# Sliding-window attention block with sinks, gating and two RMS norms

A Trainium2 kernel in Tile, and a series of changes to it. Each change is traced through the code, then its result is given.

The kernel multiplies each projection tile as float32r high and low halves, accumulating in four `ps_m` banks, with the row norm applied afterwards through `rbc`. `evacuate` turns each tile into keys and values, queries or a gate. `at` and `tick` spread the attention stages `scores`, `turn` and `attend` between weight chunks, at eight ticks per projection tile after the first four, while `keep_in_program_order` fixes the order of matmuls and transposes. Gated outputs go to `gT` in DRAM and return through `load_g` for the output projection, which adds the residual and applies the final norm. Tiles share slots by tag, and recorded accesses order every write, read and slot reuse.

## The reference

~~~python
import jax, jax.numpy as jnp
from jax import lax
import numpy as np
D_MODEL = 4096
BATCH = 1
SEQ = 512
DEPTH = 1
N_MIXERS = 2
HEAD_DIM = 64
N_Q_HEADS = D_MODEL // HEAD_DIM
N_KV_HEADS = N_Q_HEADS // 8
GROUP = N_Q_HEADS // N_KV_HEADS
ATTN_INNER = N_Q_HEADS * HEAD_DIM
KV_DIM = N_KV_HEADS * HEAD_DIM
ATTN_IN_COLS = 2 * ATTN_INNER + 2 * KV_DIM
WINDOW = 128
BLOCK = 128
CONV_INNER = D_MODEL
CONV_WIDTH = 31
CONV_IN_COLS = 3 * CONV_INNER
N_ATTN_LAYERS = (DEPTH + N_MIXERS - 1) // N_MIXERS
N_CONV_LAYERS = DEPTH // N_MIXERS
EPS = 1e-5
kernel_name = "hybrid_swa_sink_conformer_conv"
def rms_norm(x, g):
    xf = x.astype(jnp.float32)
    xf = xf * lax.rsqrt(jnp.mean(xf * xf, axis=-1, keepdims=True) + EPS)
    return (xf * g.astype(jnp.float32)).astype(x.dtype)
def layer_norm(x, g, b):
    xf = x.astype(jnp.float32)
    mu = jnp.mean(xf, axis=-1, keepdims=True)
    var = jnp.mean(jnp.square(xf - mu), axis=-1, keepdims=True)
    y = (xf - mu) * lax.rsqrt(var + EPS) * g.astype(jnp.float32) + b.astype(jnp.float32)
    return y.astype(x.dtype)
def banded_sink_attention(q, k, v, sinks):
    B, S = q.shape[0], q.shape[1]
    nb = S // BLOCK
    qb = q.reshape(B, nb, BLOCK, N_KV_HEADS, GROUP, HEAD_DIM)
    kb = k.reshape(B, nb, BLOCK, N_KV_HEADS, HEAD_DIM)
    vb = v.reshape(B, nb, BLOCK, N_KV_HEADS, HEAD_DIM)
    kk = jnp.concatenate([jnp.concatenate([jnp.zeros_like(kb[:, :1]), kb[:, :-1]], axis=1), kb], axis=2)
    vv = jnp.concatenate([jnp.concatenate([jnp.zeros_like(vb[:, :1]), vb[:, :-1]], axis=1), vb], axis=2)
    scale = HEAD_DIM ** -0.5
    s = jnp.einsum('bnqkgd,bnskd->bnkgqs', qb, kk).astype(jnp.float32) * scale
    qi = jnp.arange(BLOCK)[:, None]
    kj = jnp.arange(2 * BLOCK)[None, :]
    diff = BLOCK + qi - kj
    band = (diff >= 0) & (diff < WINDOW)
    valid_prev = (jnp.arange(nb)[:, None, None] > 0) | (kj >= BLOCK)[None]
    mask = band[None] & valid_prev
    s = jnp.where(mask[None, :, None, None], s, -jnp.inf)
    sink = sinks.astype(jnp.float32).reshape(N_KV_HEADS, GROUP)[None, None, :, :, None, None]
    m = jnp.maximum(jnp.max(s, axis=-1, keepdims=True), sink)
    e = jnp.exp(s - m)
    p = e / (jnp.sum(e, axis=-1, keepdims=True) + jnp.exp(sink - m))
    o = jnp.einsum('bnkgqs,bnskd->bnqkgd', p.astype(v.dtype), vv)
    return o.reshape(B, S, ATTN_INNER)
def attention_mixer(h, w_in, b_in, sinks, w_out, b_out):
    B, S, _ = h.shape
    proj = h @ w_in + b_in
    q, k, v, z = jnp.split(proj, [ATTN_INNER, ATTN_INNER + KV_DIM, ATTN_INNER + 2 * KV_DIM], axis=-1)
    q = q.reshape(B, S, N_Q_HEADS, HEAD_DIM)
    k = k.reshape(B, S, N_KV_HEADS, HEAD_DIM)
    v = v.reshape(B, S, N_KV_HEADS, HEAD_DIM)
    o = banded_sink_attention(q, k, v, sinks)
    return (o * jax.nn.silu(z)) @ w_out + b_out
def conformer_conv_mixer(h, w_in, b_in, dw_w, dw_b, ln_g, ln_b, w_out, b_out):
    proj = h @ w_in + b_in
    a, g, z = jnp.split(proj, 3, axis=-1)
    u = a * jax.nn.sigmoid(g)
    u = lax.conv_general_dilated(
        u, dw_w[:, None, :].astype(u.dtype), window_strides=(1,),
        padding=[(CONV_WIDTH - 1, 0)], dimension_numbers=('NWC', 'WIO', 'NWC'),
        feature_group_count=CONV_INNER) + dw_b
    u = jax.nn.silu(layer_norm(u, ln_g, ln_b))
    return (u * jax.nn.silu(z)) @ w_out + b_out
def setup_inputs(seed: int = 0) -> dict:
    key = jax.random.key(seed)
    ks = jax.random.split(key, 18)
    nrm = jax.random.normal
    NA, NC = N_ATTN_LAYERS, N_CONV_LAYERS
    return {
        "x": nrm(ks[0], (BATCH, SEQ, D_MODEL), jnp.float32),
        "norm_g": 1.0 + 0.01 * nrm(ks[1], (DEPTH, D_MODEL), jnp.float32),
        "attn_w_in": nrm(ks[2], (NA, D_MODEL, ATTN_IN_COLS), jnp.float32) * D_MODEL ** -0.5,
        "attn_b_in": 0.01 * nrm(ks[3], (NA, ATTN_IN_COLS), jnp.float32),
        "attn_sinks": 0.5 * nrm(ks[4], (NA, N_Q_HEADS), jnp.float32),
        "attn_w_out": nrm(ks[5], (NA, ATTN_INNER, D_MODEL), jnp.float32) * ATTN_INNER ** -0.5,
        "attn_b_out": 0.01 * nrm(ks[6], (NA, D_MODEL), jnp.float32),
        "conv_w_in": nrm(ks[7], (NC, D_MODEL, CONV_IN_COLS), jnp.float32) * D_MODEL ** -0.5,
        "conv_b_in": 0.01 * nrm(ks[8], (NC, CONV_IN_COLS), jnp.float32),
        "conv_dw_w": nrm(ks[9], (NC, CONV_WIDTH, CONV_INNER), jnp.float32) * CONV_WIDTH ** -0.5,
        "conv_dw_b": 0.01 * nrm(ks[10], (NC, CONV_INNER), jnp.float32),
        "conv_ln_g": 1.0 + 0.01 * nrm(ks[11], (NC, CONV_INNER), jnp.float32),
        "conv_ln_b": 0.01 * nrm(ks[12], (NC, CONV_INNER), jnp.float32),
        "conv_w_out": nrm(ks[13], (NC, CONV_INNER, D_MODEL), jnp.float32) * CONV_INNER ** -0.5,
        "conv_b_out": 0.01 * nrm(ks[14], (NC, D_MODEL), jnp.float32),
        "final_g": 1.0 + 0.01 * nrm(ks[15], (D_MODEL,), jnp.float32),
    }
def reference(x, norm_g, attn_w_in, attn_b_in, attn_sinks, attn_w_out, attn_b_out,
              conv_w_in, conv_b_in, conv_dw_w, conv_dw_b, conv_ln_g, conv_ln_b,
              conv_w_out, conv_b_out, final_g):
    for i in range(DEPTH):
        h = rms_norm(x, norm_g[i])
        j = i // N_MIXERS
        if i % N_MIXERS == 0:
            x = x + attention_mixer(h, attn_w_in[j], attn_b_in[j], attn_sinks[j],
                                    attn_w_out[j], attn_b_out[j])
        else:
            x = x + conformer_conv_mixer(h, conv_w_in[j], conv_b_in[j], conv_dw_w[j], conv_dw_b[j],
                                         conv_ln_g[j], conv_ln_b[j], conv_w_out[j], conv_b_out[j])
    return rms_norm(x, final_g)
_drawn_inputs = setup_inputs
def setup_inputs(seed=0):
    import zlib
    import numpy as np
    out = dict(_drawn_inputs(seed))
    spreads = {}
    factors = {'norm_g': 8.0,
     'attn_b_in': 8.0,
     'attn_sinks': 64.0,
     'attn_b_out': 200.0,
     'final_g': 180.856}
    for name, (base, spread) in spreads.items():
        noise = np.random.default_rng([zlib.crc32(name.encode()), seed]).standard_normal(out[name].shape)
        drawn = base * np.exp(spread * noise) if base else spread * noise
        out[name] = __import__('jax').numpy.asarray(drawn.astype(out[name].dtype))
    for name, factor in factors.items():
        out[name] = (out[name] * factor).astype(out[name].dtype)
    return out
~~~

## The kernel

This version passes the check below.

~~~python
from contextlib import ExitStack
import concourse.bass as bass
import concourse.tile as tile
from concourse import mybir
from concourse.masks import make_identity
from concourse._compat import with_exitstack
F32 = mybir.dt.float32
F32R = mybir.dt.float32r
I32 = mybir.dt.int32
AF = mybir.ActivationFunctionType
ALU = mybir.AluOpType
AX = mybir.AxisListType
P = 128
D = 4096
S = 512
HD = 64
NH = 64
NG = 8
KT = D // P
NB = S // P
KC = 4
NC = KT // KC
TPG = 9
NT = NG * TPG
QH = P // 2
TILES = ("kv", "q0", "q1", "z0", "q2", "z1", "q3", "z2", "z3")
CW = 512
NCC = D // CW
EPS = 1e-5
SCALE = HD ** -0.5
BIG = -3.0e38
RAW = 6
WB = 4
HOLD = 16
@with_exitstack
def hybrid_block_kernel(
    ctx: ExitStack,
    tc: tile.TileContext,
    x: bass.AP,
    xT: bass.AP,
    norm_g: bass.AP,
    w_in: bass.AP,
    b_in: bass.AP,
    sinks: bass.AP,
    w_out: bass.AP,
    b_out: bass.AP,
    final_g: bass.AP,
    out: bass.AP,
):
    nc = tc.nc
    PS = bass.MemoryType.PSUM
    const = ctx.enter_context(tc.tile_pool(name="const", bufs=1))
    ps_m = ctx.enter_context(tc.tile_pool(name="ps_m", bufs=4, space=PS))
    wpool = ctx.enter_context(tc.tile_pool(name="wpool", bufs=1))
    xg = ctx.enter_context(tc.tile_pool(name="xg", bufs=1))
    small = ctx.enter_context(tc.tile_pool(name="small", bufs=1))
    dram = ctx.enter_context(tc.tile_pool(name="dram", bufs=1, space=bass.MemoryType.DRAM))
    ident = const.tile([P, P], F32, name="ident")
    make_identity(nc, ident)
    mask = const.tile([P, 2, QH], F32, name="mask")
    nc.gpsimd.memset(mask, 1.0)
    for h in range(2):
        rows = mask[h * QH:(h + 1) * QH]
        nc.gpsimd.affine_select(
            out=rows, in_=rows, pattern=[[0, 2], [-1, QH]], compare_op=ALU.is_ge,
            fill=0.0, base=0, channel_multiplier=1,
        )
    one = const.tile([P, 1], F32, name="one")
    nc.vector.memset(one, 0.0)
    nc.scalar.activation(one, one, AF.Exp)
    gcol = const.tile([P, KT], F32, name="gcol")
    nc.sync.dma_start(gcol, norm_g)
    bcol = const.tile([P, NT], F32, name="bcol")
    nc.gpsimd.dma_start(bcol, b_in)
    sink = const.tile([P, NH // 2], F32, name="sink")
    for h in range(2):
        nc.gpsimd.dma_start(
            sink[h * QH:(h + 1) * QH], sinks[h:h + 1].broadcast_to([QH, NH // 2])
        )
    nsink = const.tile([P, NH // 2], F32, name="nsink")
    nc.vector.tensor_scalar_mul(nsink, sink, -1.0)
    nbcol = const.tile([P, NT], F32, name="nbcol")
    nc.vector.tensor_scalar_mul(nbcol, bcol, -1.0)
    rbc = const.tile([P, S], F32, name="rbc")
    def mm(*a, **k):
        tc.keep_in_program_order(nc.tensor.matmul(*a, **k))
    def tr(*a, **k):
        tc.keep_in_program_order(nc.tensor.transpose(*a, **k))
    clock = [0, 0, 0]
    due = []
    def at(slot, fn):
        clock[2] += 1
        due.append((slot, clock[2], fn))
    def tick():
        clock[0] += 1
        for item in sorted(d for d in due if d[0] <= clock[0]):
            due.remove(item)
            item[2]()
    gT = dram.tile([KT, P, S], F32, name="gT")
    def split(src, hi, lo):
        nc.scalar.copy(hi, src)
        nc.vector.tensor_tensor(lo, src, hi.bitcast(F32), op=ALU.subtract)
    def rsqrt(v, y, n):
        a = small.tile([P, n], F32, name="rs_a", tag="rs_a", bufs=2)
        nc.scalar.activation(a, v, AF.Sqrt)
        nc.vector.reciprocal(y, a)
        nc.vector.tensor_tensor(a, y, y, op=ALU.mult)
        nc.vector.tensor_tensor(a, a, v, op=ALU.mult)
        nc.vector.tensor_scalar(a, a, -0.5, 1.5, op0=ALU.mult, op1=ALU.add)
        nc.vector.tensor_tensor(y, y, a, op=ALU.mult)
    def load_w(src):
        raw = wpool.tile([P, CW], F32, name="raw", tag="raw", bufs=RAW)
        nc.sync.dma_start(raw, src)
        hi = wpool.tile([P, CW], F32R, name="whi", tag="whi", bufs=WB)
        lo = wpool.tile([P, CW], F32R, name="wlo", tag="wlo", bufs=WB)
        split(raw, hi, lo)
        return hi, lo
    HS = S // 2
    KG = 8
    gs = {}
    def load_g(half, i):
        kc, j = divmod(2 * i, KG)
        if j == 0:
            gs[half, kc] = (
                xg.tile([P, KG, HS], F32R, name=f"gh{half}_{kc}", tag="hi", bufs=8),
                xg.tile([P, KG, HS], F32R, name=f"gl{half}_{kc}", tag="lo", bufs=8),
            )
        gh, gl = gs[half, kc]
        raw = wpool.tile([P, 2, HS], F32, name="graw", tag="raw", bufs=RAW)
        kt = 2 * i
        nc.sync.dma_start(
            raw, gT[kt:kt + 2, :, half * HS:(half + 1) * HS].rearrange("k p s -> p k s")
        )
        split(raw, gh[:, j:j + 2, :], gl[:, j:j + 2, :])
    def mm_out(half, cc, beside=None):
        acc = [ps_m.tile([P, CW], F32, name="acc") for _ in range(2)]
        for kt in range(KT):
            for fn in (beside or {}).get(kt, ()):
                fn()
            wh, wl = load_w(w_out[cc, kt])
            for tb in range(2):
                mm_block(acc[tb], half, kt, tb, wh, wl)
        return acc
    def mm_block(acc, half, kt, tb, wh, wl):
        ts = slice(tb * P, (tb + 1) * P)
        h, l = (t[:, kt % KG, ts] for t in gs[half, kt // KG])
        mm(acc, h, wh, start=(kt == 0), stop=False)
        mm(acc, h, wl, start=False, stop=False)
        mm(acc, l, wh, start=False, stop=(kt == KT - 1))
    with ExitStack() as ph:
        att = ph.enter_context(tc.tile_pool(name="att", bufs=1))
        ps_s = ph.enter_context(tc.tile_pool(name="ps_s", bufs=2, space=PS))
        ps_t = ph.enter_context(tc.tile_pool(name="ps_t", bufs=1, space=PS))
        ps_o = ph.enter_context(tc.tile_pool(name="ps_o", bufs=1, space=PS))
        xh = [None] * NC
        xl = [None] * NC
        def load_x(kc):
            xh[kc] = xg.tile([P, KC, S], F32R, name=f"xh{kc}", tag="hi", bufs=8)
            xl[kc] = xg.tile([P, KC, S], F32R, name=f"xl{kc}", tag="lo", bufs=8)
            for j in range(KC):
                kt = kc * KC + j
                raw = wpool.tile([P, S], F32, name="xraw", tag="raw", bufs=RAW)
                nc.sync.dma_start(raw, xT[kt])
                nc.scalar.activation(xh[kc][:, j, :], raw, AF.Copy, scale=gcol[:, kt:kt + 1])
                nc.vector.scalar_tensor_tensor(
                    xl[kc][:, j, :], raw, gcol[:, kt:kt + 1], xh[kc][:, j, :].bitcast(F32),
                    op0=ALU.mult, op1=ALU.subtract,
                )
        def mm_chunk(acc, t, kc):
            wh, wl = load_w(w_in[t, kc])
            for j in range(KC):
                h, l = wh[:, j * P:(j + 1) * P], wl[:, j * P:(j + 1) * P]
                xhj, xlj = xh[kc][:, j, :], xl[kc][:, j, :]
                mm(acc, h, xhj, start=(kc == 0 and j == 0), stop=False)
                mm(acc, h, xlj, start=False, stop=False)
                mm(acc, l, xhj, start=False, stop=(kc == NC - 1 and j == KC - 1))
        def scaled(acc, tag="tmp"):
            t = att.tile([P, S], F32, name=tag, tag=tag, bufs=2)
            nc.vector.tensor_tensor(t, acc, rbc, op=ALU.mult)
            return t
        ssq = small.tile([P, NB, NC], F32, name="ssq")
        def squares(b, c):
            W = D // NC
            xr = att.tile([P, W], F32, name="xr", tag="tmp", bufs=2)
            nc.gpsimd.dma_start(xr, x[b * P:(b + 1) * P, c * W:(c + 1) * W])
            nc.scalar.activation(xr, xr, AF.Square, accum_out=ssq[:, b, c:c + 1])
        def norm_row():
            v = small.tile([P, NB], F32, name="v4")
            nc.vector.tensor_reduce(v, ssq, axis=AX.X, op=ALU.add)
            nc.vector.tensor_scalar(v, v, 1.0 / D, EPS, op0=ALU.mult, op1=ALU.add)
            r = small.tile([P, NB], F32, name="r4")
            rsqrt(v, r, NB)
            pr = ps_t.tile([P, S], F32, name="pr", tag="pt")
            for b in range(NB):
                rb = att.tile([P, 2, P], F32, name="rb", tag="prob", bufs=3)[:, 0]
                nc.vector.tensor_copy(rb, r[:, b:b + 1].to_broadcast([P, P]))
                mm(pr[:, b * P:(b + 1) * P], rb, ident, start=True, stop=True)
            nc.vector.tensor_copy(rbc, pr)
        NW = S // QH + 1
        def kv_tile(g, acc):
            t = g * TPG
            b = bcol[:, t:t + 1]
            tmp = scaled(acc)
            kh = att.tile([P, S], F32R, name="kh", tag="kh", bufs=1)
            kl = att.tile([P, S], F32R, name="kl", tag="kl", bufs=1)
            nc.scalar.activation(kh[0:HD], tmp[0:HD], AF.Identity, bias=b[0:HD])
            nc.vector.scalar_tensor_tensor(
                kl[0:HD], tmp[0:HD], b[0:HD], kh[0:HD].bitcast(F32), op0=ALU.add, op1=ALU.subtract
            )
            nc.scalar.copy(kh[HD:P], kh[0:HD].bitcast(F32))
            nc.vector.tensor_copy(kl[HD:P], kl[0:HD].bitcast(F32))
            vT = att.tile([P, QH + S + QH], F32, name="vT", tag="vT", bufs=1)
            nc.gpsimd.memset(vT[HD:P, 0:QH], 0.0)
            nc.gpsimd.memset(vT[HD:P, QH + S:], 0.0)
            nc.scalar.activation(vT[HD:P, QH:QH + S], tmp[HD:P], AF.Identity, bias=b[HD:P])
            vv = att.tile([P, NW, 2, HD], F32R, name="vv", tag="vv", bufs=1)
            vw = att.tile([P, NW - 1, 2, HD], F32R, name="vw", tag="vw", bufs=1)
            def values(m0, m1):
                pv = ps_t.tile([P, m1 - m0, HD], F32, name="pv", tag="pt")
                for m in range(m0, m1):
                    tr(pv[:, m - m0, :], vT[HD:P, m * QH:m * QH + P], ident[HD:P, HD:P])
                hi, lo = (vv[:, m0:m1, i, :] for i in range(2))
                nc.scalar.copy(hi, pv)
                nc.vector.tensor_tensor(lo, pv, hi.bitcast(F32), op=ALU.subtract)
            def twice():
                nc.gpsimd.tensor_copy(vw[0:QH], vv[0:QH, 1:].bitcast(F32))
                nc.gpsimd.tensor_copy(vw[QH:P], vv[QH:P, :NW - 1].bitcast(F32))
            at(clock[0] + 1, lambda: values(0, 5))
            at(clock[0] + 2, lambda: (values(5, NW), twice()))
            return kh, kl, vv, vw
        def q_tile(g, p, acc):
            t = g * TPG + TILES.index(f"q{p}")
            b = bcol[:, t:t + 1]
            tmp = scaled(acc)
            q2 = att.tile([P, S // QH, 2, QH], F32R, name="q2", tag="q2", bufs=2)
            tv = tmp.rearrange("p (u q) -> p u q", q=QH)
            lo, hi = slice(0, HD), slice(HD, P)
            for h, own, other in ((0, lo, hi), (1, hi, lo)):
                nc.scalar.activation(q2[own, :, h, :], tv[own], AF.Identity, bias=b[own])
                nc.vector.scalar_tensor_tensor(
                    q2[other, :, h, :], tv[own], b[own], q2[own, :, h, :].bitcast(F32),
                    op0=ALU.add, op1=ALU.subtract,
                )
            return q2
        def scores(g, p, n, q2, kh, kl):
            hh = slice(g * 4 + p, g * 4 + p + 1)
            ps = ps_s.tile([P, 2, QH + P], F32, name="ps")
            for u in range(2):
                t0 = n * P + u * QH
                k0 = max(t0 - P, 0)
                o = ps[:, u, k0 - (t0 - P):]
                qb = q2[:, 2 * n + u]
                mm(o, qb, kh[:, k0:t0 + QH], start=True, stop=False)
                mm(o, qb, kl[:, k0:t0 + QH], start=False, stop=True)
            if n == 0:
                for u in range(2):
                    nc.vector.memset(ps[:, u, 0:P - u * QH], BIG)
            nc.vector.copy_predicated(ps[:, :, 0:QH], mask.bitcast(I32), ps[:, :, P:])
            nm = small.tile([P, 2], F32, name="nm", tag="nm", bufs=3)
            nc.vector.tensor_reduce(nm, ps[:, :, 0:P], axis=AX.X, op=ALU.max, negate=True)
            nc.vector.tensor_scalar(
                nm, nm, SCALE, nsink[:, hh], op0=ALU.mult, op1=ALU.min
            )
            es = small.tile([P, 2], F32, name="es", tag="es", bufs=3)
            pr = att.tile([P, 2, P], F32, name="prob", tag="prob", bufs=3)
            den = small.tile([P, 2], F32, name="den", tag="den", bufs=3)
            for u in range(2):
                nc.scalar.activation(
                    pr[:, u, :], ps[:, u, 0:P], AF.Exp, bias=nm[:, u:u + 1], scale=SCALE,
                    accum_out=den[:, u:u + 1],
                )
            nc.scalar.activation(es, nm, AF.Exp, bias=sink[:, hh])
            nc.vector.tensor_tensor(den, den, es, op=ALU.add)
            nc.vector.reciprocal(den, den)
            for u in range(2):
                nc.vector.tensor_scalar_mul(pr[:, u, :], pr[:, u, :], den[:, u:u + 1])
            return pr
        def turn(n, pr):
            pt = ps_t.tile([P, 2, P], F32, name="pt", tag="pt")
            for u in range(2):
                tr(pt[:, u, :], pr[:, u, :], ident)
            wh = att.tile([P, 2, P], F32R, name="wh", tag="wh", bufs=2)
            wl = att.tile([P, 2, P], F32R, name="wl", tag="wl", bufs=2)
            ww = att.tile([P, 2, P], F32R, name="ww", tag="ww", bufs=2)
            lo, hi = slice(0, QH), slice(QH, P)
            nc.scalar.copy(wh, pt)
            nc.vector.tensor_tensor(wl, pt, wh.bitcast(F32), op=ALU.subtract)
            def keep(out, src, own):
                nc.gpsimd.affine_select(
                    out=out, in_=src.bitcast(F32), fill=0.0,
                    pattern=[[0, 4], [1 if own else -1, QH]],
                    compare_op=ALU.is_ge if own else ALU.is_gt,
                    base=0, channel_multiplier=-1 if own else 1,
                )
            keep(ww[lo], wh[lo], True)
            keep(ww[hi], wl[lo], True)
            if n:
                keep(wh[lo], wh[lo], False)
                keep(wl[lo], wl[lo], False)
            return wh, wl, ww
        def attend(po, n, parts, vv, vw):
            wh, wl, ww = parts
            for u in range(2):
                m = 2 * n + u
                o = po[:, u]
                if m:
                    mm(o, vv[:, m - 1, :, :], wh[:, u], start=True, stop=False)
                    mm(o, vv[:, m - 1, :, :], wl[:, u], start=False, stop=False)
                mm(o, vw[:, m, :, :], ww[:, u], start=(m == 0), stop=True)
        LAG, STEP = 2, 3
        def pair(g, p, q2, kh, kl, vv, vw, then):
            lo, hi = slice(0, HD), slice(HD, P)
            po, o = [None], [None]
            def first(n):
                pr = scores(g, p, n, q2, kh, kl)
                at(clock[0] + LAG, lambda: second(n, pr))
            def second(n, pr):
                parts = turn(n, pr)
                at(clock[0] + LAG, lambda: third(n, parts))
            def third(n, parts):
                if n % 2 == 0:
                    po[0] = ps_o.tile([P, 2, 2, P], F32, name="po")
                attend(po[0][:, n % 2], n, parts, vv, vw)
                if n % 2 == 0:
                    return
                if n == 1:
                    o[0] = att.tile([P, S], F32, name="o", tag="o", bufs=2)
                ov = o[0].rearrange("p (m u q) -> p m u q", m=NB // 2, q=QH)[:, n // 2]
                pq = po[0].rearrange("p n u (h q) -> p (n u) h q", h=2)
                for h, own, other in ((0, lo, hi), (1, hi, lo)):
                    ot = att.tile([P, 4, QH], F32, name="ot", tag="ot", bufs=2)
                    nc.scalar.copy(ot[own], pq[other, :, h, :])
                    nc.vector.tensor_tensor(ov[own], pq[own, :, h, :], ot[own], op=ALU.add)
                if n == NB - 1:
                    then(o[0])
            for n in range(NB):
                clock[1] = max(clock[1] + (STEP if g else LAG), clock[0] + LAG)
                at(clock[1], lambda n=n: first(n))
        def gate(g, p, acc):
            t = g * TPG + TILES.index(f"z{p}")
            z = scaled(acc, "z")
            e = att.tile([P, S], F32, name="e", tag="tmp", bufs=2)
            nc.scalar.activation(e, z, AF.Exp, scale=-1.0, bias=nbcol[:, t:t + 1])
            nc.scalar.activation(e, e, AF.Ln, bias=1.0)
            nc.scalar.activation(e, e, AF.Exp, scale=-1.0)
            nc.vector.scalar_tensor_tensor(z, z, bcol[:, t:t + 1], e, op0=ALU.add, op1=ALU.mult)
            return z
        def finish(g, p, o, z):
            nc.vector.tensor_tensor(o, o, z, op=ALU.mult)
            nc.gpsimd.dma_start(gT[g * 4 + p], o)
        kv = [None]
        have = {}
        def both(g, p, **k):
            got = have.setdefault((g, p), {})
            got.update(k)
            if len(got) == 2:
                finish(g, p, got["o"], got["z"])
        def evacuate(t, acc):
            g, i = divmod(t, TPG)
            if TILES[i] == "kv":
                kv[0] = kv_tile(g, acc)
                return
            p = int(TILES[i][1])
            if TILES[i][0] == "q":
                pair(g, p, q_tile(g, p, acc), *kv[0], lambda o: both(g, p, o=o))
            else:
                both(g, p, z=gate(g, p, acc))
        NPRE = 4
        accs = [ps_m.tile([P, S], F32, name="acc") for _ in range(NPRE)]
        rows = [(b, c) for b in range(NB) for c in range(NC)]
        for kc in range(NC):
            load_x(kc)
            if kc == NC - 1:
                norm_row()
            for t in range(NPRE):
                mm_chunk(accs[t], t, kc)
                if kc == NC - 1:
                    evacuate(t, accs[t])
                elif kc:
                    for _ in range(2):
                        if rows:
                            squares(*rows.pop(0))
        for t in range(NPRE, NT):
            acc = ps_m.tile([P, S], F32, name="acc")
            for kc in range(NC):
                mm_chunk(acc, t, kc)
                if t == NT - 1 and kc:
                    load_g(0, 2 * kc - 2)
                    load_g(0, 2 * kc - 1)
                tick()
            evacuate(t, acc)
        while due:
            tick()
    outp = ctx.enter_context(tc.tile_pool(name="outp", bufs=1))
    def scale_out(half, tb, y, sq, pieces):
        r0 = half * HS + tb * P
        r = small.tile([P, 1], F32, name="r1", tag="r1", bufs=2)
        def root():
            v = small.tile([P, 1], F32, name="v1", tag="v1", bufs=2)
            nc.vector.tensor_reduce(v, sq, axis=AX.X, op=ALU.add)
            nc.vector.tensor_scalar(v, v, 1.0 / D, EPS, op0=ALU.mult, op1=ALU.add)
            rsqrt(v, r, 1)
        def piece(i):
            w = D // pieces
            c = slice(i * w, (i + 1) * w)
            if i % 3 == 1:
                nc.scalar.mul(y[:, c], y[:, c], r)
            else:
                nc.vector.tensor_scalar_mul(y[:, c], y[:, c], r)
            nc.sync.dma_start(out[r0:r0 + P, c], y[:, c])
        return [root] + [lambda i=i: piece(i) for i in range(pieces)]
    later = []
    for half in range(2):
        ys = [outp.tile([P, D], F32, name=f"y{tb}", tag="y", bufs=2) for tb in range(2)]
        sq = [small.tile([P, NCC], F32, name=f"sq{tb}", tag="sq", bufs=4) for tb in range(2)]
        def bring(cc):
            cs = slice(cc * CW, (cc + 1) * CW)
            bo = outp.tile([P, CW], F32, name="bo", tag="bo", bufs=1)
            nc.gpsimd.dma_start(bo, b_out[:, cs].broadcast_to([P, CW]))
            fg = outp.tile([P, CW], F32, name="fg", tag="fg", bufs=2)
            nc.gpsimd.dma_start(fg, final_g[:, cs].broadcast_to([P, CW]))
            xbs = []
            for tb in range(2):
                r0 = half * HS + tb * P
                xb = outp.tile([P, CW], F32, name="xb", tag="xb", bufs=3)
                nc.gpsimd.dma_start(xb, x[r0:r0 + P, cs])
                nc.gpsimd.tensor_tensor(xb, xb, bo, op=ALU.add)
                xbs.append(xb)
            return fg, xbs
        def land(tb, cc, acc, fg, xb):
            y = ys[tb][:, cc * CW:(cc + 1) * CW]
            nc.vector.tensor_tensor(xb, acc, xb, op=ALU.add)
            nc.scalar.activation(y, xb, AF.Square, accum_out=sq[tb][:, cc:cc + 1])
            nc.vector.tensor_tensor(y, xb, fg, op=ALU.mult)
        last = half == 1
        for cc in range(NCC - last):
            fg, xbs = bring(cc)
            beside = {}
            if half == 0 and cc == 0:
                beside = {4: [lambda: load_g(0, 14)], 14: [lambda: load_g(0, 15)]}
            elif half == 0:
                for j, kt in enumerate((3, 13, 23)):
                    i = 3 * (cc - 1) + j
                    if i < KT // 2:
                        beside[kt] = [lambda i=i: load_g(1, i)]
            elif cc == 0:
                beside = {1 + 3 * i: [fn] for i, fn in enumerate(later)}
            elif cc == NCC - 2:
                held = {}
                def hold(kt):
                    i, j = divmod(kt - HOLD, 4)
                    if j == 0:
                        held[i] = (
                            xg.tile([P, 4, CW], F32R, name=f"wh{i}", tag="hi", bufs=8),
                            xg.tile([P, 4, CW], F32R, name=f"wl{i}", tag="lo", bufs=8),
                        )
                    raw = wpool.tile([P, CW], F32, name="raw", tag="raw", bufs=RAW)
                    nc.sync.dma_start(raw, w_out[NCC - 1, kt])
                    split(raw, *(w[:, j, :] for w in held[i]))
                beside = {2 * i: [lambda kt=HOLD + i: hold(kt)] for i in range(KT - HOLD)}
            acc = mm_out(half, cc, beside)
            for tb in range(2):
                land(tb, cc, acc[tb], fg, xbs[tb])
        if not last:
            for tb in range(2):
                fns = scale_out(half, tb, ys[tb], sq[tb], 4)
                later += fns
            continue
        fg, xbs = bring(NCC - 1)
        acc = [ps_m.tile([P, CW], F32, name="acc") for _ in range(2)]
        for kt in range(HOLD):
            wh, wl = load_w(w_out[NCC - 1, kt])
            for tb in range(2):
                mm_block(acc[tb], half, kt, tb, wh, wl)
        for tb in range(2):
            for kt in range(HOLD, KT):
                i, j = divmod(kt - HOLD, 4)
                wh, wl = (w[:, j, :] for w in held[i])
                mm_block(acc[tb], half, kt, tb, wh, wl)
            land(tb, NCC - 1, acc[tb], fg, xbs[tb])
            for fn in scale_out(half, tb, ys[tb], sq[tb], 8):
                fn()
def _columns():
    cols = []
    for g in range(NG):
        cols += range(D + g * HD, D + (g + 1) * HD)
        cols += range(D + NG * HD + g * HD, D + NG * HD + (g + 1) * HD)
        for name in TILES[1:]:
            c = g * 512 + int(name[1]) * P + (D + 2 * NG * HD if name[0] == "z" else 0)
            cols += range(c, c + P)
    return cols
def kernel(x, norm_g, attn_w_in, attn_b_in, attn_sinks, attn_w_out, attn_b_out, final_g, **_):
    import numpy as np
    import concourse.bacc as bacc
    from concourse.bass_utils import run_bass_kernel_spmd
    cols = _columns()
    x2 = np.ascontiguousarray(x[0])
    w = np.asarray(attn_w_in)[0][:, cols]
    arrays = {
        "x": x2,
        "xT": np.ascontiguousarray(x2.T).reshape(KT, P, S),
        "norm_g": np.ascontiguousarray(np.asarray(norm_g)[0].reshape(KT, P).T),
        "w_in": np.ascontiguousarray(
            w.reshape(NC, KC, P, NT, P).transpose(3, 0, 2, 1, 4)
        ).reshape(NT, NC, P, KC * P),
        "b_in": np.ascontiguousarray(np.asarray(attn_b_in)[0][cols].reshape(NT, P).T),
        "sinks": np.ascontiguousarray(np.asarray(attn_sinks)[0].reshape(NH // 2, 2).T),
        "w_out": np.ascontiguousarray(
            np.asarray(attn_w_out)[0].reshape(KT, P, NCC, CW).transpose(2, 0, 1, 3)
        ),
        "b_out": np.ascontiguousarray(np.asarray(attn_b_out)[0])[None],
        "final_g": np.ascontiguousarray(final_g)[None],
    }
    nc = bacc.Bacc("TRN2", target_bir_lowering=False, num_devices=1)
    args = [
        nc.dram_tensor(f"in_{k}", a.shape, mybir.dt.from_np(a.dtype), kind="ExternalInput").ap()
        for k, a in arrays.items()
    ]
    y = nc.dram_tensor("out_y", (S, D), F32, kind="ExternalOutput").ap()
    with tile.TileContext(nc, schedule_with_timeline_sim=True) as tc:
        hybrid_block_kernel(tc, *args, y)
    r = run_bass_kernel_spmd(nc, [{f"in_{k}": a for k, a in arrays.items()}], core_ids=[0])
    return r.results[0]["out_y"].reshape(1, S, D)
~~~

## The check

Each version is built for the chip and then run in the instruction-level simulator with its race detector on. The run must end, and the outputs must be finite and agree with the reference within bounds. A version can fail by a data race (a PSUM bank conflict among them), a semaphore race, a deadlock, NaN or inf, wrong values, a read of memory that it has not written, or a refusal by the build. The simulator fills memory that was never written with NaN and refuses most reads of bytes that still belong to an earlier tile. Tile gives a tile its slot at its first write; tiles of one tag take their slots in the order in which the code first writes them, while other ready work may be reordered; a deadlock over slots is found when the kernel is built.

## Change 1, to the kernel above

~~~diff
--- before.py
+++ after.py
@@ -65,9 +65,9 @@
             out=rows, in_=rows, pattern=[[0, 2], [-1, QH]], compare_op=ALU.is_ge,
             fill=0.0, base=0, channel_multiplier=1,
         )
-    one = const.tile([P, 1], F32, name="one")
-    nc.vector.memset(one, 0.0)
-    nc.scalar.activation(one, one, AF.Exp)
+    ones = const.tile([P, P], F32, name="ones")
+    nc.vector.memset(ones, 0.0)
+    nc.scalar.activation(ones, ones, AF.Exp)
     gcol = const.tile([P, KT], F32, name="gcol")
     nc.sync.dma_start(gcol, norm_g)
     bcol = const.tile([P, NT], F32, name="bcol")
@@ -86,11 +86,10 @@
         tc.keep_in_program_order(nc.tensor.matmul(*a, **k))
     def tr(*a, **k):
         tc.keep_in_program_order(nc.tensor.transpose(*a, **k))
-    clock = [0, 0, 0]
+    clock = [0, 0]
     due = []
     def at(slot, fn):
-        clock[2] += 1
-        due.append((slot, clock[2], fn))
+        due.append((slot, len(due), fn))
     def tick():
         clock[0] += 1
         for item in sorted(d for d in due if d[0] <= clock[0]):
@@ -192,8 +191,8 @@
             rsqrt(v, r, NB)
             pr = ps_t.tile([P, S], F32, name="pr", tag="pt")
             for b in range(NB):
-                rb = att.tile([P, 2, P], F32, name="rb", tag="prob", bufs=3)[:, 0]
-                nc.vector.tensor_copy(rb, r[:, b:b + 1].to_broadcast([P, P]))
+                rb = small.tile([P, P], F32, name="rb", tag="rb", bufs=2)
+                nc.vector.tensor_scalar_mul(rb, ones, r[:, b:b + 1])
                 mm(pr[:, b * P:(b + 1) * P], rb, ident, start=True, stop=True)
             nc.vector.tensor_copy(rbc, pr)
         NW = S // QH + 1
@@ -309,8 +308,9 @@
                 mm(o, vw[:, m, :, :], ww[:, u], start=(m == 0), stop=True)
         LAG, STEP = 2, 3
         def pair(g, p, q2, kh, kl, vv, vw, then):
+            o = att.tile([P, S], F32, name="o", tag="o", bufs=2)
             lo, hi = slice(0, HD), slice(HD, P)
-            po, o = [None], [None]
+            po = [None]
             def first(n):
                 pr = scores(g, p, n, q2, kh, kl)
                 at(clock[0] + LAG, lambda: second(n, pr))
@@ -323,27 +323,26 @@
                 attend(po[0][:, n % 2], n, parts, vv, vw)
                 if n % 2 == 0:
                     return
-                if n == 1:
-                    o[0] = att.tile([P, S], F32, name="o", tag="o", bufs=2)
-                ov = o[0].rearrange("p (m u q) -> p m u q", m=NB // 2, q=QH)[:, n // 2]
+                ov = o.rearrange("p (m u q) -> p m u q", m=NB // 2, q=QH)[:, n // 2]
                 pq = po[0].rearrange("p n u (h q) -> p (n u) h q", h=2)
                 for h, own, other in ((0, lo, hi), (1, hi, lo)):
                     ot = att.tile([P, 4, QH], F32, name="ot", tag="ot", bufs=2)
                     nc.scalar.copy(ot[own], pq[other, :, h, :])
                     nc.vector.tensor_tensor(ov[own], pq[own, :, h, :], ot[own], op=ALU.add)
                 if n == NB - 1:
-                    then(o[0])
+                    then(o)
             for n in range(NB):
-                clock[1] = max(clock[1] + (STEP if g else LAG), clock[0] + LAG)
+                clock[1] = max(clock[1] + STEP, clock[0] + LAG)
                 at(clock[1], lambda n=n: first(n))
         def gate(g, p, acc):
             t = g * TPG + TILES.index(f"z{p}")
             z = scaled(acc, "z")
             e = att.tile([P, S], F32, name="e", tag="tmp", bufs=2)
             nc.scalar.activation(e, z, AF.Exp, scale=-1.0, bias=nbcol[:, t:t + 1])
-            nc.scalar.activation(e, e, AF.Ln, bias=1.0)
-            nc.scalar.activation(e, e, AF.Exp, scale=-1.0)
-            nc.vector.scalar_tensor_tensor(z, z, bcol[:, t:t + 1], e, op0=ALU.add, op1=ALU.mult)
+            nc.gpsimd.tensor_scalar_add(z, z, bcol[:, t:t + 1])
+            nc.vector.tensor_scalar_add(e, e, 1.0)
+            nc.vector.reciprocal(e, e)
+            nc.gpsimd.tensor_tensor(z, z, e, op=ALU.mult)
             return z
         def finish(g, p, o, z):
             nc.vector.tensor_tensor(o, o, z, op=ALU.mult)
~~~

The change widens `one` to `ones` for building `rb`, keys `due` by `len(due)`, spaces every group's `first` calls by `STEP`, and computes the gate's sigmoid with `reciprocal` and GpSimd. Two things are to be checked: whether group 0's last `turn` and `attend` can finish when the next `values` holds `pt` and needs `vv`, and whether entries of `due` never tie on slot and `len(due)`.

Group 0's `first` calls fall on slots 3 to 48. The last runs `turn` at 50 and `attend` at 52, while `evacuate(9)` at clock 48 puts `values(0, 5)` on 49. `pv` takes the one `pt` slot; its copy needs the one `vv` slot, which the `attend` at 52 must still read. That `attend` needs the `turn` at 50, whose `pt` waits for `pv`. This circle is a fault.

Group 0's stages occupy different residues modulo 3. Slots 49 and 50, shared with `values`, carry keys 1 and 2, then 1 and 3. Later groups share no slot, so nothing ties.

By tag, `att` needs 46 KiB: `q2` 8; `tmp`, `z`, `o`, `vw` 16; `vv`, `vT` 7; `wh`, `wl`, `ww` 6; `prob` 3; `kh`, `kl`, `ot` 6. `xg` holds 128 KiB and `wpool` 28. With `ones`, `const` is 4,544 B; with two `rb`, `small` is 1,824 B. The Trainium skill's SBUF page leaves 208 KiB, so at most 46,880 B remain against 47,104. `att` cannot be placed, and it must be before its tiles contend for slots.

Verdict: the build refuses it.

Result: the version was refused by the build.

~~~text
ValueError: Not enough space for pool "att" with 46 kb per partition, max_allocated=0 in MemoryType.SB. There was 45.625 kb per partition left
  Pool allocated at kernel.py:150
  line 520, in kernel: hybrid_block_kernel(tc, *args, y)
~~~

## Change 2, to the kernel above

~~~diff
--- before.py
+++ after.py
@@ -149,7 +149,7 @@
         mm(acc, l, wh, start=False, stop=(kt == KT - 1))
     with ExitStack() as ph:
         att = ph.enter_context(tc.tile_pool(name="att", bufs=1))
-        ps_s = ph.enter_context(tc.tile_pool(name="ps_s", bufs=2, space=PS))
+        ps_s = ph.enter_context(tc.tile_pool(name="ps_s", bufs=1, space=PS))
         ps_t = ph.enter_context(tc.tile_pool(name="ps_t", bufs=1, space=PS))
         ps_o = ph.enter_context(tc.tile_pool(name="ps_o", bufs=1, space=PS))
         xh = [None] * NC
@@ -181,7 +181,7 @@
         ssq = small.tile([P, NB, NC], F32, name="ssq")
         def squares(b, c):
             W = D // NC
-            xr = att.tile([P, W], F32, name="xr", tag="tmp", bufs=2)
+            xr = att.tile([P, W], F32, name="xr", tag=("tmp", "z")[c % 2], bufs=2)
             nc.gpsimd.dma_start(xr, x[b * P:(b + 1) * P, c * W:(c + 1) * W])
             nc.scalar.activation(xr, xr, AF.Square, accum_out=ssq[:, b, c:c + 1])
         def norm_row():
@@ -341,9 +341,10 @@
             z = scaled(acc, "z")
             e = att.tile([P, S], F32, name="e", tag="tmp", bufs=2)
             nc.scalar.activation(e, z, AF.Exp, scale=-1.0, bias=nbcol[:, t:t + 1])
-            nc.scalar.activation(e, e, AF.Ln, bias=1.0)
-            nc.scalar.activation(e, e, AF.Exp, scale=-1.0)
-            nc.vector.scalar_tensor_tensor(z, z, bcol[:, t:t + 1], e, op0=ALU.add, op1=ALU.mult)
+            nc.gpsimd.tensor_scalar_add(z, z, bcol[:, t:t + 1])
+            nc.vector.tensor_scalar_add(e, e, one)
+            nc.vector.reciprocal(e, e)
+            nc.gpsimd.tensor_tensor(z, z, e, op=ALU.mult)
             return z
         def finish(g, p, o, z):
             nc.vector.tensor_tensor(o, o, z, op=ALU.mult)
~~~

The change cuts `ps_s` to one buffer, alternates `xr` between tags `tmp` and `z`, and computes the gate's sigmoid with an add of `one`, `reciprocal` and GpSimd operations. Two things are to be checked: whether each `ps` is released by its `Exp` reads without waiting on later `scores`, and whether `one` holds 1.0 and `z` keeps its unbiased value until the gate's `Exp` has read it.

Each `ps` is written by four matmuls, then by `memset` (at `n = 0`) and `copy_predicated`, and read by `tensor_reduce` and the two `Exp` calls; nothing reads it afterwards. The `Exp` calls need `nm`, a `den` slot and one of three `prob` slots. The `prob` slot of three `scores` earlier is freed by transposes at least four ticks back, so they stand earlier in matmul order. The next `scores` matmul can wait for the single slot without holding up anything those `Exp` calls need. `ps_m`, `ps_s`, `ps_t` and `ps_o` take 4 + 1 + 1 + 1 = 7 banks.

`one` is set to 0.0 and passed through `Exp`, so it holds 1.0 on every partition. In `gate`, the `Exp` reads `z` with bias `nbcol`, giving e to the power −(z + b). `nc.gpsimd.tensor_scalar_add` writes the same `z` later in the code, and the recorded read orders that write behind it. Adding 1, `reciprocal` and the last product give (z + b) times its sigmoid. `z`, `e` and `bcol` lie in SBUF, where GpSimd may work. The `xr` tiles in tag `z` match its 2 KiB and `bufs=2`, and each ends at its `Square`.

Verdict: it passes the check.

Result: the version passed the check.

## Change 3, on top of change 2

~~~diff
--- before.py
+++ after.py
@@ -23,7 +23,7 @@
 TPG = 9
 NT = NG * TPG
 QH = P // 2
-TILES = ("kv", "q0", "q1", "z0", "q2", "z1", "q3", "z2", "z3")
+TILES = ("kv", "q0", "q1", "z0", "z1", "q2", "q3", "z2", "z3")
 CW = 512
 NCC = D // CW
 EPS = 1e-5
@@ -32,6 +32,7 @@
 RAW = 6
 WB = 4
 HOLD = 16
+AHEAD = 150
 @with_exitstack
 def hybrid_block_kernel(
     ctx: ExitStack,
@@ -149,7 +150,7 @@
         mm(acc, l, wh, start=False, stop=(kt == KT - 1))
     with ExitStack() as ph:
         att = ph.enter_context(tc.tile_pool(name="att", bufs=1))
-        ps_s = ph.enter_context(tc.tile_pool(name="ps_s", bufs=1, space=PS))
+        ps_s = ph.enter_context(tc.tile_pool(name="ps_s", bufs=2, space=PS))
         ps_t = ph.enter_context(tc.tile_pool(name="ps_t", bufs=1, space=PS))
         ps_o = ph.enter_context(tc.tile_pool(name="ps_o", bufs=1, space=PS))
         xh = [None] * NC
@@ -181,7 +182,7 @@
         ssq = small.tile([P, NB, NC], F32, name="ssq")
         def squares(b, c):
             W = D // NC
-            xr = att.tile([P, W], F32, name="xr", tag=("tmp", "z")[c % 2], bufs=2)
+            xr = att.tile([P, W], F32, name="xr", tag="tmp", bufs=2)
             nc.gpsimd.dma_start(xr, x[b * P:(b + 1) * P, c * W:(c + 1) * W])
             nc.scalar.activation(xr, xr, AF.Square, accum_out=ssq[:, b, c:c + 1])
         def norm_row():
~~~

The change moves `z1` ahead of `q2` in `TILES`, adds the constant `AHEAD`, returns `ps_s` to two buffers and puts every `xr` back in tag `tmp`. Two things are to be checked: whether `finish` frees a slot of tag `z` for each later gate tile in the new order, and whether `_columns`, `bcol` and `TILES.index` assign each projection tile the same columns.

In group 0, `z0` is gated at clock 0 and `z1` at 8. The first two pairs run `first` on slots 2 to 8 and 10 to 16, and the last `third` follows four ticks later, so `finish` reads `z0` at 12 and `z1` at 20. `z2` comes at 32 and `z3` at 40, with their `o` ready at 28 and 36. For a later group whose `kv` lands at clock T, the gates come at T+24, T+32, T+56 and T+64, and the `o` tiles at T+23, T+35, T+55 and T+67. No third `z` is written before an earlier `finish` has been issued, so two slots serve. The group's last `attend`, at T+67, is still issued before the next group's `values` at T+73, so `vv` and `pt` close no circle.

`_columns` walks `TILES[1:]` and derives each column range from the name, and `w_in` and `b_in` are both built from that list. `evacuate` reads `TILES[i]`, and `q_tile` and `gate` take the bias index from `TILES.index`. All follow one tuple of nine names, equal to `TPG`, so weights, bias and handler agree.

`ps_s` at two makes 4 + 2 + 1 + 1 = 8 banks, `xr` keeps `bufs=2` in `tmp`, and nothing reads `AHEAD`.

Verdict: it passes the check.

Result: the version passed the check.

## Change 4, on top of change 3

~~~diff
--- before.py
+++ after.py
@@ -23,7 +23,7 @@
 TPG = 9
 NT = NG * TPG
 QH = P // 2
-TILES = ("kv", "q0", "q1", "z0", "z1", "q2", "q3", "z2", "z3")
+TILES = ("kv", "q0", "q1", "z0", "q2", "z1", "q3", "z2", "z3")
 CW = 512
 NCC = D // CW
 EPS = 1e-5
@@ -32,7 +32,6 @@
 RAW = 6
 WB = 4
 HOLD = 16
-AHEAD = 150
 @with_exitstack
 def hybrid_block_kernel(
     ctx: ExitStack,
@@ -66,9 +65,9 @@
             out=rows, in_=rows, pattern=[[0, 2], [-1, QH]], compare_op=ALU.is_ge,
             fill=0.0, base=0, channel_multiplier=1,
         )
-    one = const.tile([P, 1], F32, name="one")
-    nc.vector.memset(one, 0.0)
-    nc.scalar.activation(one, one, AF.Exp)
+    ones = const.tile([P, P], F32, name="ones")
+    nc.vector.memset(ones, 0.0)
+    nc.scalar.activation(ones, ones, AF.Exp)
     gcol = const.tile([P, KT], F32, name="gcol")
     nc.sync.dma_start(gcol, norm_g)
     bcol = const.tile([P, NT], F32, name="bcol")
@@ -87,11 +86,10 @@
         tc.keep_in_program_order(nc.tensor.matmul(*a, **k))
     def tr(*a, **k):
         tc.keep_in_program_order(nc.tensor.transpose(*a, **k))
-    clock = [0, 0, 0]
+    clock = [0, 0]
     due = []
     def at(slot, fn):
-        clock[2] += 1
-        due.append((slot, clock[2], fn))
+        due.append((slot, len(due), fn))
     def tick():
         clock[0] += 1
         for item in sorted(d for d in due if d[0] <= clock[0]):
@@ -193,8 +191,8 @@
             rsqrt(v, r, NB)
             pr = ps_t.tile([P, S], F32, name="pr", tag="pt")
             for b in range(NB):
-                rb = att.tile([P, 2, P], F32, name="rb", tag="prob", bufs=3)[:, 0]
-                nc.vector.tensor_copy(rb, r[:, b:b + 1].to_broadcast([P, P]))
+                rb = small.tile([P, P], F32, name="rb", tag="rb", bufs=2)
+                nc.vector.tensor_scalar_mul(rb, ones, r[:, b:b + 1])
                 mm(pr[:, b * P:(b + 1) * P], rb, ident, start=True, stop=True)
             nc.vector.tensor_copy(rbc, pr)
         NW = S // QH + 1
@@ -233,13 +231,12 @@
             t = g * TPG + TILES.index(f"q{p}")
             b = bcol[:, t:t + 1]
             tmp = scaled(acc)
-            q2 = att.tile([P, S // QH, 2, QH], F32R, name="q2", tag="q2", bufs=2)
-            tv = tmp.rearrange("p (u q) -> p u q", q=QH)
+            q2 = att.tile([P, 2, S], F32R, name="q2", tag="q2", bufs=2)
             lo, hi = slice(0, HD), slice(HD, P)
             for h, own, other in ((0, lo, hi), (1, hi, lo)):
-                nc.scalar.activation(q2[own, :, h, :], tv[own], AF.Identity, bias=b[own])
+                nc.scalar.activation(q2[own, h, :], tmp[own], AF.Identity, bias=b[own])
                 nc.vector.scalar_tensor_tensor(
-                    q2[other, :, h, :], tv[own], b[own], q2[own, :, h, :].bitcast(F32),
+                    q2[other, h, :], tmp[own], b[own], q2[own, h, :].bitcast(F32),
                     op0=ALU.add, op1=ALU.subtract,
                 )
             return q2
@@ -250,7 +247,7 @@
                 t0 = n * P + u * QH
                 k0 = max(t0 - P, 0)
                 o = ps[:, u, k0 - (t0 - P):]
-                qb = q2[:, 2 * n + u]
+                qb = q2[:, :, t0:t0 + QH]
                 mm(o, qb, kh[:, k0:t0 + QH], start=True, stop=False)
                 mm(o, qb, kl[:, k0:t0 + QH], start=False, stop=True)
             if n == 0:
@@ -310,8 +307,9 @@
                 mm(o, vw[:, m, :, :], ww[:, u], start=(m == 0), stop=True)
         LAG, STEP = 2, 3
         def pair(g, p, q2, kh, kl, vv, vw, then):
+            o = att.tile([P, S], F32, name="o", tag="o", bufs=2)
             lo, hi = slice(0, HD), slice(HD, P)
-            po, o = [None], [None]
+            po = [None]
             def first(n):
                 pr = scores(g, p, n, q2, kh, kl)
                 at(clock[0] + LAG, lambda: second(n, pr))
@@ -324,18 +322,16 @@
                 attend(po[0][:, n % 2], n, parts, vv, vw)
                 if n % 2 == 0:
                     return
-                if n == 1:
-                    o[0] = att.tile([P, S], F32, name="o", tag="o", bufs=2)
-                ov = o[0].rearrange("p (m u q) -> p m u q", m=NB // 2, q=QH)[:, n // 2]
+                ov = o.rearrange("p (m u q) -> p m u q", m=NB // 2, q=QH)[:, n // 2]
                 pq = po[0].rearrange("p n u (h q) -> p (n u) h q", h=2)
                 for h, own, other in ((0, lo, hi), (1, hi, lo)):
                     ot = att.tile([P, 4, QH], F32, name="ot", tag="ot", bufs=2)
                     nc.scalar.copy(ot[own], pq[other, :, h, :])
                     nc.vector.tensor_tensor(ov[own], pq[own, :, h, :], ot[own], op=ALU.add)
                 if n == NB - 1:
-                    then(o[0])
+                    then(o)
             for n in range(NB):
-                clock[1] = max(clock[1] + (STEP if g else LAG), clock[0] + LAG)
+                clock[1] = max(clock[1] + STEP, clock[0] + LAG)
                 at(clock[1], lambda n=n: first(n))
         def gate(g, p, acc):
             t = g * TPG + TILES.index(f"z{p}")
@@ -343,7 +339,7 @@
             e = att.tile([P, S], F32, name="e", tag="tmp", bufs=2)
             nc.scalar.activation(e, z, AF.Exp, scale=-1.0, bias=nbcol[:, t:t + 1])
             nc.gpsimd.tensor_scalar_add(z, z, bcol[:, t:t + 1])
-            nc.vector.tensor_scalar_add(e, e, one)
+            nc.vector.tensor_scalar_add(e, e, 1.0)
             nc.vector.reciprocal(e, e)
             nc.gpsimd.tensor_tensor(z, z, e, op=ALU.mult)
             return z
~~~

The change restores the earlier `TILES` order, drops `AHEAD`, builds `rb` from `ones`, keys `due` by its length, applies `STEP` to every group, and stores `q2` by head. Two things are to be checked: whether `qb` presents both heads' 64 queries in the order `scores` expects, and whether group 0's last `turn` and `attend` can complete beside the next group's `values` on `pt` and `vv`.

`q2` is `[P, 2, S]` and `qb = q2[:, :, t0:t0 + QH]`. Column h·64 + q is head h, query t0 + q, which matches the halves of `mask` and `sink`, so the order is right. In memory, however, the 128 columns are 64 elements of step 1 from t0 and 64 more from 512 + t0. The two free dimensions cannot merge into one.

`STEP` puts group 0's last `first` on slot 48, its `turn` on 50 and its `attend` on 52. `evacuate(9)` puts `values(0, 5)` on 49. `pv` holds the only `pt` while its copy waits for the only `vv`; the `attend` that frees `vv` needs that `turn`, which needs `pt`. This is a slot circle. `ones` and two `rb` also bring `const` and `small` to 6,368 B, more than the 6 KiB left beside 128, 28 and 46 KiB in 208.

Both those faults belong to slot and pool placement. Tick 3 calls `scores` while the code is being traced, and `mm(o, qb, kh[:, k0:t0 + QH], start=True, stop=False)` needs a stationary operand with one free dimension. The build stops there first.

Verdict: the build refuses it.

Result: the version was refused by the build.

~~~text
AssertionError: matmul: the stationary operand (lhsT) lowers to [[1024, 128], [512, 2], [1, 64]], which must be a [K, M] pattern with exactly one free dimension (got 3 dims including the partition dim); slice or rearrange lhsT so its free dims merge (the compiler back end: "RHS AP can only have one free dimension")
  line 335, in <lambda>: at(clock[1], lambda n=n: first(n))
  line 314, in first: pr = scores(g, p, n, q2, kh, kl)
  line 251, in scores: mm(o, qb, kh[:, k0:t0 + QH], start=True, stop=False)
  line 86, in mm: tc.keep_in_program_order(nc.tensor.matmul(*a, **k))
~~~

## Change 5, to the kernel above

~~~diff
--- before.py
+++ after.py
@@ -149,7 +149,7 @@
         mm(acc, l, wh, start=False, stop=(kt == KT - 1))
     with ExitStack() as ph:
         att = ph.enter_context(tc.tile_pool(name="att", bufs=1))
-        ps_s = ph.enter_context(tc.tile_pool(name="ps_s", bufs=2, space=PS))
+        ps_s = ph.enter_context(tc.tile_pool(name="ps_s", bufs=1, space=PS))
         ps_t = ph.enter_context(tc.tile_pool(name="ps_t", bufs=1, space=PS))
         ps_o = ph.enter_context(tc.tile_pool(name="ps_o", bufs=1, space=PS))
         xh = [None] * NC
@@ -181,7 +181,7 @@
         ssq = small.tile([P, NB, NC], F32, name="ssq")
         def squares(b, c):
             W = D // NC
-            xr = att.tile([P, W], F32, name="xr", tag="tmp", bufs=2)
+            xr = att.tile([P, W], F32, name="xr", tag=("tmp", "z")[c % 2], bufs=2)
             nc.gpsimd.dma_start(xr, x[b * P:(b + 1) * P, c * W:(c + 1) * W])
             nc.scalar.activation(xr, xr, AF.Square, accum_out=ssq[:, b, c:c + 1])
         def norm_row():
~~~

The change cuts `ps_s` from two buffers to one and alternates the `xr` tiles of `squares` between tags `tmp` and `z`. Two things are to be checked: whether the one `ps` slot is freed by both `Exp` reads before the next `scores` matmul writes it, and whether `xr` tiles in tag `z` are released before `gate` first writes its `z` there.

Inside one `scores` call, `ps` is filled by matmuls, patched by `memset` and `copy_predicated`, reduced into `nm`, and read last by the two `Exp` calls. The following `scores` is issued at least two ticks later, and its first matmul waits for those reads. The `Exp` calls wait for `nm`, for `den`, and for a `prob` slot out of three. The `prob` tile of three calls earlier is released by the transposes of its `turn`, issued at least four ticks before. Everything the `Exp` calls need therefore stands ahead of the waiting matmul in matmul order, and one slot closes no circle. The banks are 4 + 1 + 1 + 1 = 7.

`rows` has 32 entries, and eight are taken per `kc` from `kc = 1`, so all are issued by `kc = 4`. Sixteen have odd `c` and use tag `z`, with the same 2 KiB and `bufs=2` as the gate's tiles. Each is written by one DMA and used last by its in-place `Square`, which depends on nothing but that load. `gate` first writes `z` at `kc = 7`, in `evacuate(3)`, and takes a slot once a `Square` has released it. `norm_row` still reads a full `ssq`.

Verdict: it passes the check.

Result: the version passed the check.
